# Two-layer hybrid decoder: SSD, mLSTM, paged latent and cross attention

A Trainium2 kernel in raw Bass, and a series of changes to it. Each change is traced through the code, then its result is given.

The kernel runs DEPTH = 2 layers over 256 prompt tokens and NB = 8 decode samples, with one instruction stream per engine inside a hardware loop over the layers. Weight chunks arrive through a two-slot `ring` that the Pool queue fills, with `slot_in` and `slot_free` passing each slot between Pool and TensorE. For every decode sample, TensorE transposes latent pages into bank 0 of `ps` (`turn`), ScalarE copies them to `latT` (`copy_pair`), and TensorE forms keys and scores from them (`keys`), which ScalarE squares and VectorE sums and turns into a softmax. Work on one sample overlaps the end of the sample before it, passed along as `before`. All ordering between engines is by counted semaphores: a `Signal` turns a layer and a count into a wait value, and `before` is an offset matched by increments made ahead of the loop.

## The inputs

The reference program's inputs, by name, type and shape:

~~~text
x_prompt: float32 [1, 256, 1024]
x_sample: float32 [8, 1, 1024]
mem_prompt: float32 [1, 256, 1024]
cache_mla_latent: float32 [2, 160, 128, 256]
cache_mla_krope: float32 [2, 160, 128, 64]
cache_mem_k: float32 [2, 8, 256, 4, 128]
cache_mem_v: float32 [2, 8, 256, 4, 128]
state_ssm: float32 [2, 8, 8, 64, 128]
state_ssm_conv: float32 [2, 8, 3, 1024]
state_mlstm_C: float32 [2, 8, 4, 128, 128]
state_mlstm_n: float32 [2, 8, 4, 128]
state_mlstm_m: float32 [2, 8, 4]
state_mlstm_conv: float32 [2, 8, 3, 512]
page_table: int32 [8, 16]
norm_g: float32 [2, 1024]
w_in: float32 [2, 1024, 5328]
conv_a_w: float32 [2, 4, 1024]
conv_a_b: float32 [2, 1024]
dt_bias: float32 [2, 8]
a_log: float32 [2, 8]
d_skip: float32 [2, 8]
ssd_norm_g: float32 [2, 512]
conv_b_w: float32 [2, 4, 512]
conv_b_b: float32 [2, 512]
w_mq: float32 [2, 4, 128, 128]
w_mk: float32 [2, 4, 128, 128]
w_mv: float32 [2, 4, 128, 128]
b_i: float32 [2, 4]
b_f: float32 [2, 4]
ml_norm_g: float32 [2, 512]
q_norm_g: float32 [2, 384]
kv_norm_g: float32 [2, 256]
w_uq: float32 [2, 384, 4, 192]
w_uk: float32 [2, 256, 4, 128]
w_uv: float32 [2, 256, 4, 128]
qn_nope_g: float32 [2, 128]
qn_rope_g: float32 [2, 64]
kn_nope_g: float32 [2, 128]
kn_rope_g: float32 [2, 64]
mem_norm_g: float32 [2, 1024]
w_mem_k: float32 [2, 1024, 512]
w_mem_v: float32 [2, 1024, 512]
xk_norm_g: float32 [2, 128]
xq_norm_g: float32 [2, 128]
w_out: float32 [2, 2048, 1024]
final_norm_g: float32 [1024]
~~~

## The kernel

This version passes the check below. Parts that the changes do not touch are left out, as marked.

~~~python
import math
from contextlib import ExitStack
import numpy as np
import concourse.bass as bass
from concourse import mybir
from concourse.alu_op_type import AluOpType as ALU
F32 = mybir.dt.float32
ACT = mybir.ActivationFunctionType
AXX = mybir.AxisListType.X
P = 128
DEPTH, D_MODEL, SEQ, NB = 2, 1024, 256, 8
T = SEQ + NB
KT = D_MODEL // P
HEADS = 4
SSD_HEADS, SSD_W = 8, 64
ROPE = 64
Q_TILES, KV_TILES = 3, 2
PAGES, PAGE, POOL = 16, 128, 160
MEM = 256
EPS = 1e-6
NEG = -1.0e30
MLA_SCALE = (P + ROPE) ** -0.5
X_SCALE = P ** -0.5
K_SCALE = P ** -0.5
CONV, GATE, KR, CQ, CKV, XQ, OG, Z = 0, 12, 13, 14, 17, 19, 23, 27
IN_TILES = 43
CT = 12
OUT_TILES, MIX_TILES = 8, 16
NORMS = 10
IN_CHUNKS = (IN_TILES + 1) // 2
FILL = IN_TILES // 4
C_NORM, C_CW, C_CB, C_SSD, C_ML, C_Q, C_KV = 0, 8, 56, 68, 72, 76, 79
C_QNN, C_QNR, C_KNN, C_KNR, C_MEM, C_XK, C_XQ, C_D = 81, 82, 83, 84, 85, 93, 94, 95
C_FIN, C_DTB, C_ALOG, C_BI, C_BF, C_M0, C_N0, C_ST = 99, 107, 108, 109, 110, 111, 119, 151
N_PAR = C_ST + CT * 3 * NB
K_ID, K_ONE, K_MASK, K_TRI, K_ROT, K_COS, K_SIN, K_SEL, K_EXP, K_EPS = (
    0, 128, 392, 776, 1160, 1224, 1488, 1752, 2776, 3288)
N_CST = 3289
SLOT = 2048
CHUNKS = 38
R_MK, R_MV, R_UQ, R_MLQK, R_MLV, R_OUT = 22, 24, 26, 28, 29, 30
ROWS = 2048
ROW_B, ROW_C, ROW_K, ROW_Q, ROW_X = 0, 256, 512, 1024, 1536
class Signal:
    def __init__(self, sem, per_layer, before=0):
        self.sem, self.per_layer, self.before = sem, per_layer, before
    def __call__(self, l, n):
        return self.sem, l * self.per_layer + (n + self.before)
def build(nc, d):
    ctx = ExitStack()
    with ctx:
        def sb(name, shape, dt=F32):
            return ctx.enter_context(nc.sbuf_tensor(name, shape, dt))
        def sig(name, per_layer=1, before=0):
            return Signal(ctx.enter_context(nc.semaphore(name)), per_layer, before)
# ... lines 56 to 71 left out
        QR = sb("QR", [ROPE, HEADS + 1, T])
# ... lines 73 to 95 left out
        ps = ctx.enter_context(nc.psum_tensor("ps", [P, 8, 512], F32))
# ... lines 97 to 133 left out
        conv_a, conv_d, xc_ready, z_ready = sig("conv_tap3"), sig("conv_done"), sig("xc_ready"), sig("z_ready")
        g_raw, g_neg, g_log, g_scan, g_exp, g_wend, g_pe, g_out = (
            sig(f"gates_{x}") for x in ("raw", "neg", "log", "scan", "exp", "wend", "mm", "out"))
        conv_saved = sig("conv_saved", 16)
        m_sq, m_ss, m_rs = sig("mem_squares"), sig("mem_sums"), sig("mem_rstd")
        mem_ready = sig("mem_ready")
        n_in = sig("norm_in", 4)
        n_sq, n_ss, n_rs, n_out = (sig(f"norm_{x}", NORMS) for x in ("squares", "sums", "rstd", "out"))
        mv_mm, mv_out, lv_mm, lv_out = sig("memv_mm"), sig("memv_out"), sig("latv_mm"), sig("latv_out")
        r_mm, r_out = sig("rot_mm"), sig("rot_out")
        s_mm, s_max, s_exp, s_p, s_t, s_pt, s_y, s_o = (
            sig(f"att_{x}", 8) for x in ("scores", "max", "exp", "prob", "probT", "probT_sb", "y", "out"))
        pre_in, pre_mm, pre_out, pre_row = sig("pre_in"), sig("pre_mm", 3), sig("pre_out"), sig("pre_rows", 2)
        tok_mm, tok_act, tok_dve = sig("tok_mm", 7), sig("tok_act", 4), sig("tok_dve", 3)
# ... lines 148 to 152 left out
        fin_mm, fin_out, fin_saved = sig("fin_mm"), sig("fin_out"), sig("fin_saved", 48)
        rows_saved = sig("rows_saved", 16)
        lat_in = [sig("lat0_in", 16 * 32 * 4), sig("lat1_in", 16 * 32 * 4)]
        mk_in, mv_in, rows_in = sig("memk_in", 16 * NB), sig("memv_in", 16 * NB), sig("rows_in", 16 * NB)
        st_in = [sig("state0_in", 32 * 4), sig("state1_in", 32 * 4)]
        st_saved = [sig("state0_saved", 32 * 4, 32), sig("state1_saved", 32 * 4, 32)]
        t_mm, t_sb, pair_mm = sig("latT", 8 * NB), sig("latT_sb", 8 * NB, 1), sig("pair_mm", 8 * NB, 2)
        k_mm, k_sq, k_red = sig("key_mm", PAGES * NB), sig("key_squares", PAGES * NB, 4), sig("key_sums", PAGES * NB, 2)
        k_rs, mx_in, mx_all, s_sub = sig("key_rstd", NB), sig("max_in", NB, 2), sig("max_all", NB), sig("shifted", NB)
        p_exp, p_sum, cx_mm, cx_out = sig("probs", NB), sig("prob_sums", NB), sig("context", NB, 2), sig("context_out", NB, 2)
        rows_used, memk_used, decayed, st_new = (
            sig("rows_used", NB), sig("memk_used", NB), sig("decayed", NB), sig("state_new", NB))
        ns_in, uv_mm, a_ready = sig("nstate_in"), sig("uv_mm"), sig("sample_out")
# ... lines 166 to 171 left out
        def _(sp):
            sp.dma_start(cst[:, :], d["cst"]).then_inc(first.sem, 16)
            sp.dma_start(memn, d["memT"]).then_inc(first.sem, 16)
            sp.dma_start(xT[:, :, :], d["xT"]).then_inc(first.sem, 16)
            sp.dma_start(pages[:, :], d["pages"]).then_inc(first.sem, 16)
            sp.wait_ge(first.sem, 64)
            def one(name, i):
                return d[name][bass.ds(i, 1)].rearrange("o p n -> p (o n)")
            def load_pages(l, b, u):
                sp.wait_ge(*cx_mm(l, b - 1))
                for j in range(PAGES):
                    page = sp.value_load(pages[0:1, bass.ds(l * (NB * PAGES) + (b * PAGES + j), 1)],
                                         min_val=0, max_val=DEPTH * POOL - 1)
                    sp.dma_start(latb[u][:, j, :], one("lat", page)).then_inc(lat_in[u].sem, 16)
                    half = ROPE * (j // 8)
                    sp.dma_start(kr[half:half + ROPE, u, j % 8, :], one("krope", page)).then_inc(lat_in[u].sem, 16)
            def load_states(l, b, u, k):
                sp.wait_ge(*st_saved[u](l, 32 * k))
                sp.dma_start(states[:, u, 0, :], one("ssm", l * NB + b)).then_inc(st_in[u].sem, 16)
                sp.dma_start(states[:, u, 1, :], one("mlC", l * NB + b)).then_inc(st_in[u].sem, 16)
            def load_rows(l, b):
                if type(b) is not int or b:
                    sp.wait_ge(*memk_used(l, b))
                sp.dma_start(memk, one("memk", l * NB + b)).then_inc(mk_in.sem, 16)
                if type(b) is not int or b:
                    sp.wait_ge(*rows_used(l, b))
                sp.dma_start(rows[:, :], d["rowscr"][bass.ds(b, 1), :].rearrange("o n -> (o n)")
                             .partition_broadcast(P)).then_inc(rows_in.sem, 16)
                if type(b) is not int or b:
                    sp.wait_ge(*cx_mm(l, b))
                sp.dma_start(uT[:, 1024:2048], one("memv", l * NB + b)).then_inc(mv_in.sem, 16)
            with sp.Fori(0, DEPTH) as l:
# ... lines 204 to 218 left out
                sp.wait_ge(*mv_out(l, 1))
                sp.dma_start(one("o_mv", l), A1[:, 1024:2048]).then_inc(kv_saved.sem, 16)
                sp.wait_ge(*n_out(l, 4))
                sp.dma_start(d["o_lat"][bass.ds(l, 1)].rearrange("o p c t -> p (o c) t"),
                             pt[:, CKV:CKV + 2, :]).then_inc(saved.sem, 16)
                sp.wait_ge(*r_out(l, 1))
                sp.dma_start(one("o_kr", l), QR[:, HEADS, :]).then_inc(saved.sem, 16)
                sp.wait_ge(*g_scan(l, 1))
                sp.dma_start(one("o_m", l), mT[0:4, :]).then_inc(saved.sem, 16)
                sp.wait_ge(*pre_row(l, 2))
                sp.dma_start(d["rowscr"], rows[0:NB, :]).then_inc(rows_saved.sem, 16)
                sp.wait_ge(*rows_saved(l, 16))
                load_rows(l, 0)
                sp.wait_ge(*fin_out(l, 1))
                sp.dma_start(one("o_ssm", l), scr[:, 0:512]).then_inc(fin_saved.sem, 16)
                sp.dma_start(one("o_C", l), scr[:, 512:1024]).then_inc(fin_saved.sem, 16)
                sp.dma_start(one("o_n", l), scr[0:1, 1024:1536]).then_inc(fin_saved.sem, 16)
                load_pages(l, 1, 1)
                load_states(l, 1, 1, 0)
# ... lines 238 to 243 left out
                sp.wait_ge(*ns_in(l, 1))
                sp.dma_start(one("o_ns", l), par[:, C_N0:C_N0 + 32]).then_inc(saved.sem, 16)
                sp.wait_ge(*saved(l, 80))
                sp.wait_ge(*conv_saved(l, 16))
                sp.wait_ge(*fin_saved(l, 48))
                sp.sem_inc(layer_free.sem, 1)
            sp.wait_ge(f_out.sem, 1)
            sp.dma_start(d["o_y"], u3).then_inc(y_saved.sem, 16)
            sp.wait_ge(y_saved.sem, 16)
        @block.gpsimd
        def _(pool):
            def chunk(l, n, u, wide=2048):
                pool.wait_ge(*slot_free(l, n - 1))
                weights = d["weights"][bass.ds(pool.snap(CHUNKS * l + n), 1)].rearrange("o p n -> p (o n)")
                pool.dma_start(ring[:, u, 0:wide], weights[:, 0:wide]).then_inc(slot_in[u].sem, 16)
            with pool.Fori(0, DEPTH) as l:
                with pool.Fori(0, R_UQ // 2) as i:
                    for u in range(2):
                        chunk(l, 2 * i + u, u)
                for u in range(2):
                    chunk(l, R_UQ + u, u, 1152)
                for u in range(2):
                    chunk(l, R_MLQK + u, u, 1024)
                for u in range(2):
                    chunk(l, R_OUT + u, u)
                with pool.Fori(0, NB // 2) as i:
                    for u in range(2):
                        b = 2 * i + u
                        pool.wait_ge(*st_in[u](l, 32 * i + 32))
                        pool.wait_ge(*g_out(l, 1))
                        for s, factor in ((0, da[:, :, :]), (1, gb[:, 0])):
                            st = states[:, u, s, :].rearrange("p (h n) -> p h n", h=4)
                            f = factor[:, bass.ds(b, 1), :].rearrange("p o h -> p (o h)").unsqueeze(2).broadcast_to([P, 4, P])
                            ins = nc.gpsimd.tensor_tensor(st, st, f, ALU.mult)
                        ins.then_inc(decayed.sem, 1)
                        pool.wait_ge(*mx_in(l, b + 1))
                        nc.gpsimd.tensor_tensor(sm[:, u, 56:64], sm[:, u, 0:8], ones[:, 0:8], ALU.mult)
                        pool.drain()
                        nc.gpsimd.partition_all_reduce(sm[:, u, 8:16], sm[:, u, 56:64], P, bass.bass_isa.ReduceOp.max
                                                       ).then_inc(mx_all.sem, 1)
                with pool.Fori(1, OUT_TILES // 2) as i:
                    for c in range(2):
                        chunk(l, 2 * i + (R_OUT + c), c)
        @block.tensor
        def _(pe):
            mm = nc.tensor.matmul
            def slot(l, n):
                pe.wait_ge(*slot_in[n % 2](l, 16 * (n // 2 + 1)))
                return ring[:, n % 2, :]
            def tile_mm(l, m, u, a, bank):
                w = ring[:, u, a * 1024:(a + 1) * 1024].rearrange("p (k m) -> p k m", k=KT)
                for k in range(KT):
                    last = mm(ps[:, bank, 0:T], w[:, k, :], u3[:, k, :], start=k == 0, stop=k == KT - 1)
                last.then_inc(pj_mm.sem, 1)
                return last
            def sums(l, k, tiles, each, width, rows_=P):
                pe.wait_ge(*n_sq(l, k + 1))
                if k:
                    pe.wait_ge(*n_rs(l, k))
                for bank in range(tiles // each):
                    for j in range(each):
                        last = mm(ps[:, 4 + bank, 0:width], ones[0:rows_, :], nsq[0:rows_, bank * each + j, 0:width],
                                  start=j == 0, stop=j == each - 1)
                last.then_inc(n_ss.sem, 1)
            def scores(l, h):
                x = h < 4
                if h >= 2:
                    pe.wait_ge(*s_max(l, h - 1))
                for q in range(2):
                    out = ps[:, h % 2, q * 256:(q + 1) * 256]
                    tokens = slice(q * P, (q + 1) * P)
                    if x:
                        last = mm(out, pt[:, XQ + h, tokens], mkT[:, h, :], start=True, stop=True)
                    else:
                        mm(out, qn[:, h - 4, tokens], kn[:, h - 4, 0:SEQ], start=True, stop=False)
                        last = mm(out, QR[:, h - 4, tokens], QR[:, HEADS, 0:SEQ], start=False, stop=True)
                last.then_inc(s_mm.sem, 1)
            def masked(l, item):
                if item >= 2:
                    pe.wait_ge(*st_out(l, item - 1))
                k, q = (xc[:, 4 + item], xc[:, 6 + item]) if item < 2 else (mlk[:, item - 2], mlq[:, item - 2])
                mm(ps[:, 6 + item % 2, 0:256], k[:, 0:P], q[:, 0:256], start=True, stop=True)
                mm(ps[:, 6 + item % 2, 256:384], k[:, P:256], q[:, P:256], start=True, stop=True
                   ).then_inc(st_mm.sem, 1)
            def spread(l, n):
                if n >= 2:
                    pe.wait_ge(*seg_out(l, n - 1))
                if n >= 10:
                    pe.wait_ge(*em_out(l, n - 9))
                h, row = (n, acum[:, 0:SEQ]) if n < 8 else (n - 8, nmx[0:4, 0:SEQ])
                k = 8 if n < 8 else 4
                sel = cst[0:k, K_SEL + h * P:K_SEL + (h + 1) * P]
                last = mm(ps[:, n % 2, 0:256], sel, row, start=True, stop=True)
                if n >= 8:
                    last = mm(ps[:, n % 2, 256:512], sel, mT[0:4, 0:SEQ], start=True, stop=True)
                last.then_inc(bc_mm.sem, 1)
# ... lines 340 to 355 left out
            def turn(l, b, u, g):
                pe.wait_ge(*t_sb(l, 8 * b + g))
                for q in range(2):
                    for c in range(2):
                        last = nc.tensor.transpose(ps[:, 0, (2 * q + c) * P:(2 * q + c + 1) * P],
                                                   latb[u][:, 2 * g + q, c * P:(c + 1) * P], ident)
                last.then_inc(t_mm.sem, 1)
            def keys(l, b, u, g):
                if g < 7:
                    turn(l, b, u, g + 1)
                pe.wait_ge(*t_sb(l, 8 * b + (g + 1)))
                col = lambda t, *i: t[i[0], bass.ds(b, 1), i[1]]
                for q in range(2):
                    j = 2 * g + q
                    pe.wait_ge(*k_sq(l, PAGES * b + (j - 3)))
                    for c in range(2):
                        last = mm(ps[:, 1 + j % 4, :], latT[:, g % 2, q, c, :], wsm[:, 0, c * 512:(c + 1) * 512],
                                  start=c == 0, stop=c == 1)
                    last.then_inc(k_mm.sem, 1)
                    at = 4 * j
                    for c in range(2):
                        last = mm(ps[:, 5 + u, at:at + 4], latT[:, g % 2, q, c, :],
                           qabs[:, bass.ds(b, 1), c, :].rearrange("p o h -> p (o h)"), start=c == 0, stop=c == 1)
                    if j < 8:
                        last = mm(ps[:, 5 + u, 64 + 8 * j:72 + 8 * j], kr[:, u, j, :],
                                  qrs[:, bass.ds(b, 1), :].rearrange("p o h -> p (o h)"), start=True, stop=True)
                last.then_inc(pair_mm.sem, 1)
            def context(l, b, u):
                pe.wait_ge(*p_sum(l, b + 1))
                pe.wait_ge(*cx_out(l, b - 1))
                pe.wait_ge(*mv_in(l, 16 * b + 16))
                at = 32 * u
                mm(ps[:, 7, at:at + 8], ones, sm[:, u, 16:24], start=True, stop=True)
                for c in range(2):
                    for j in range(PAGES):
                        mm(ps[:, 7, at + 8 + 4 * c:at + 12 + 4 * c], latb[u][:, j, c * P:(c + 1) * P], prob[:, u, j, :],
                           start=j == 0, stop=j == PAGES - 1)
                for h in range(HEADS):
                    for m in range(2):
                        last = mm(ps[:, 7, at + 16 + h:at + 17 + h], memv[:, m, h * P:(h + 1) * P],
                                  probx[:, u, m, h:h + 1], start=m == 0, stop=m == 1)
                last.then_inc(cx_mm.sem, 1)
            def sample(l, b, u, before):
                if before is not None:
                    pe.wait_ge(*mx_in(l, b - 1))
                turn(l, b, u, 0)
                for g in range(8):
                    keys(l, b, u, g)
                    if g == 4 and before is not None:
                        context(l, before, 1 - u)
# ... lines 406 to 413 left out
            with pe.Fori(0, DEPTH) as l:
# ... lines 415 to 419 left out
                with pe.Fori(0, FILL) as i:
                    for u in range(2):
                        pe.wait_ge(*u_ready(l, 1))
                        pe.wait_ge(*slot_in[u](l, 16 * i + 16))
                        for a in range(2):
                            pe.wait_ge(*(pj_dve if a else pj_act)(l, 2 * i + (u - 1)))
                            tile_mm(l, None, u, a, 2 * u + a)
                        pe.drain().then_inc(slot_free.sem, 1)
                for m in range(4 * FILL, IN_TILES):
                    if m % 2 == 0:
# ... lines 430 to 432 left out
                    if m % 2 or m == IN_TILES - 1:
                        pe.drain().then_inc(slot_free.sem, 1)
                pe.wait_ge(*g_wend(l, 1))
                for m in range(2):
# ... lines 437 to 449 left out
                for c in range(2):
                    w = slot(l, R_MK + c).rearrange("p (h k m) -> p h k m", h=2, k=KT)
                    for h in range(2):
                        for k in range(KT):
                            last = mm(ps[:, 2 * c + h, 0:MEM], w[:, h, k, :], memn[:, k, :], start=k == 0, stop=k == KT - 1)
                    last.then_inc(slot_free.sem, 1)
                pe.drain().then_inc(n_in.sem, 1)
                for c in range(2):
                    w = slot(l, R_MV + c).rearrange("p (k n) -> p k n", k=4)
                    for m in range(2):
                        for k in range(4):
                            last = mm(ps[:, 4 + m, :], memn[:, 4 * c + k, m * P:(m + 1) * P], w[:, k, :],
                                      start=c == 0 and k == 0, stop=c == 1 and k == 3)
                    last.then_inc(slot_free.sem, 1)
                pe.drain().then_inc(mv_mm.sem, 1)
                pe.wait_ge(*mv_out(l, 1))
                pe.wait_ge(*g_out(l, 1))
                sums(l, 0, 4, 1, MEM)
                sums(l, 1, 4, 1, T)
                sums(l, 2, 3, 3, T)
                sums(l, 3, 2, 2, T)
                sums(l, 4, 1, 1, T, ROPE)
                pe.wait_ge(*n_out(l, 3))
                for h in range(HEADS):
                    w = slot(l, R_UQ + h // 2)[:, 0:1152].rearrange("p (h k m) -> p h k m", h=2, k=Q_TILES)
                    for k in range(Q_TILES):
                        last = mm(ps[:, h, 0:T], w[:, h % 2, k, 0:P], pt[:, CQ + k, :], start=k == 0, stop=k == Q_TILES - 1)
                last.then_inc(n_in.sem, 1)
                sums(l, 5, 4, 1, T)
                pe.wait_ge(*n_out(l, 6))
                for h in range(HEADS):
                    w = ring[:, h // 2, 0:1152].rearrange("p (h k m) -> p h k m", h=2, k=Q_TILES)
                    for k in range(Q_TILES):
                        last = mm(ps[0:ROPE, h, 0:T], w[:, h % 2, k, P:P + ROPE], pt[:, CQ + k, :],
                                  start=k == 0, stop=k == Q_TILES - 1)
                last.then_inc(n_in.sem, 1)
                pe.drain().then_inc(slot_free.sem, 2)
                sums(l, 6, 4, 1, T, ROPE)
                pe.wait_ge(*n_out(l, 7))
                pe.wait_ge(*wsm_in(l, 16))
                for h in range(HEADS):
                    for c in range(2):
                        last = mm(ps[:, h, 0:T], wsm[:, 0, c * 512 + h * P:c * 512 + (h + 1) * P], pt[:, CKV + c, :],
                                  start=c == 0, stop=c == 1)
                last.then_inc(n_in.sem, 1)
                sums(l, 7, 4, 1, T)
                pe.wait_ge(*n_out(l, 8))
                for m in range(2):
                    for c in range(2):
                        last = mm(ps[:, 5 + m, :], pt[:, CKV + c, m * P:(m + 1) * P], wsm[:, 1, c * 512:(c + 1) * 512],
                                  start=c == 0, stop=c == 1)
                last.then_inc(lv_mm.sem, 1)
                for h in range(HEADS + 1):
                    last = mm(ps[0:ROPE, h, 0:T], cst[0:ROPE, K_ROT:K_ROT + ROPE], QR[:, h, :], start=True, stop=True)
                last.then_inc(r_mm.sem, 1)
                pe.wait_ge(*r_out(l, 1))
                pe.wait_ge(*lv_out(l, 1))
                scores(l, 0)
                for h in range(8):
                    if h < 7:
                        scores(l, h + 1)
# ... lines 511 to 532 left out
                mm(ps[:, 6, 64:96], ones, pre[:, 1, :], start=True, stop=False)
                mm(ps[:, 6, 64:96], ones[0:ROPE, :], pre[0:ROPE, 2, :], start=False, stop=True).then_inc(pre_mm.sem, 1)
                for h in range(HEADS):
                    last = mm(ps[0:NB, 7, h * P:(h + 1) * P], pt[:, XQ + h, SEQ:T], ident, start=True, stop=True)
# ... lines 537 to 546 left out
                last.then_inc(tok_mm.sem, 1)
                for m in range(2):
                    for h in range(HEADS):
                        last = mm(ps[:, 4 + m, h * P:(h + 1) * P], xc[:, 8 + h, m * P:(m + 1) * P], wq[:, 1, h, :],
                                  start=True, stop=True)
                last.then_inc(tok_mm.sem, 1)
                pe.drain().then_inc(slot_free.sem, 1)
                wvl = slot(l, R_MLV)[:, 0:512].rearrange("p (h m) -> p h m", h=4)
                pe.wait_ge(*tok_act(l, 2))
                for m in range(2):
                    for h in range(HEADS):
                        last = mm(ps[:, m, h * P:(h + 1) * P], pt[:, 8 + h, m * P:(m + 1) * P], wvl[:, h, :],
                                  start=True, stop=True)
# ... lines 560 to 568 left out
                        last = nc.tensor.transpose(ps[:, 4, m * 256 + h * P:m * 256 + (h + 1) * P],
                                                   xc[:, 4 + h, m * P:(m + 1) * P], ident)
                last.then_inc(tok_mm.sem, 1)
                for h in range(HEADS):
                    last = mm(ps[:, 7, h * NB:(h + 1) * NB], wvl[:, h, :], pt[:, 8 + h, SEQ:T], start=True, stop=True)
                last.then_inc(tok_mm.sem, 1)
                pe.drain().then_inc(slot_free.sem, 1)
                pe.wait_ge(*tok_dve(l, 2))
                for bank, tiles in ((0, xc[:, 4:8, :]), (1, mlk), (2, mlq)):
                    for h in range(4):
                        last = mm(ps[0:NB, bank, h * P:(h + 1) * P], tiles[:, h, SEQ:T], ident, start=True, stop=True)
                last.then_inc(pre_mm.sem, 1)
                pe.wait_ge(*tok_act(l, 4))
# ... lines 582 to 629 left out
                with pe.Fori(0, OUT_TILES // 2) as i:
                    for c in range(2):
# ... lines 632 to 637 left out
                        last.then_inc(o_mm.sem, 1)
                        pe.drain().then_inc(slot_free.sem, 1)
                pe.drain().then_inc(layer_free.sem, 1)
            pe.wait_ge(f_sq.sem, 1)
# ... lines 642 to 645 left out
        def _(act):
            fn = nc.scalar.activation
            def rstd(out, sums_, n):
                fn(out, sums_, ACT.Ln, bias=eps, scale=1.0 / n)
                act.drain()
                return fn(out, out, ACT.Exp, scale=-0.5)
            def norm(l, k, src, banks, n, width, rows_=P):
                if k:
                    act.wait_ge(*n_ss(l, k))
                tiles = src.shape[1]
                fn(nsq[0:rows_, 0:tiles, 0:width], src, ACT.Square).then_inc(n_sq.sem, 1)
                act.wait_ge(*n_ss(l, k + 1))
                if k:
                    act.wait_ge(*n_out(l, k))
                rstd(nrs[:, 0:banks, 0:width], ps[:, 4:4 + banks, 0:width], n).then_inc(n_rs.sem, 1)
            def probs(l, h):
                act.wait_ge(*s_max(l, h + 1))
                for q in range(2):
                    last = fn(att[:, h % 2, q, :], att[:, h % 2, q, :], ACT.Exp, bias=sm[:, h % 2, q:q + 1],
                              accum_out=sm[:, h % 2, 2 + q:3 + q])
                last.then_inc(s_exp.sem, 1)
            def copy_pair(l, b, g):
                act.wait_ge(*t_mm(l, 8 * b + (g + 1)))
                act.wait_ge(*pair_mm(l, 8 * b + (g - 1)))
                fn(latT[:, g % 2], ps[:, 0, :], ACT.Copy).then_inc(t_sb.sem, 1)
            def square(l, b, j):
                n = PAGES * b + j
                act.wait_ge(*k_mm(l, n + 1))
                act.wait_ge(*k_red(l, n - 1))
                fn(sqd[:, j % 2, :], ps[:, 1 + j % 4, :], ACT.Square).then_inc(k_sq.sem, 1)
            def key_roots(l, b, u):
                act.wait_ge(*k_red(l, PAGES * b + PAGES))
                rstd(ssq[:, u], ssq[:, u], P).then_inc(k_rs.sem, 1)
            def exps(l, b, u):
                act.wait_ge(*s_sub(l, b + 1))
                fn(prob[:, u], prob[:, u], ACT.Exp, scale=MLA_SCALE)
                fn(probx[:, u], probx[:, u], ACT.Exp, scale=X_SCALE)
                fn(sm[:, u, 24:28], sm[:, u, 24:28], ACT.Exp, scale=MLA_SCALE).then_inc(p_exp.sem, 1)
            def save_states(l, b, u):
                act.wait_ge(*st_new(l, b + 1))
                for s, name in ((0, "o_ssm_s"), (1, "o_C_s")):
                    act.dma_start(d[name][bass.ds(l * NB + b, 1)].rearrange("o p n -> p (o n)"), states[:, u, s, :]
                                  ).then_inc(st_saved[u].sem, 16)
            def sample(l, b, u, before):
                copy_pair(l, b, 0)
                if before is not None:
                    save_states(l, before, 1 - u)
                    key_roots(l, before, 1 - u)
                for g in range(8):
                    if g < 7:
                        copy_pair(l, b, g + 1)
                    square(l, b, 2 * g)
                    square(l, b, 2 * g + 1)
                    if g == 2 and before is not None:
                        exps(l, before, 1 - u)
            act.sem_inc(pj_act.sem, 2)
            act.sem_inc(t_sb.sem, 1)
            act.sem_inc(k_sq.sem, 4)
            act.wait_ge(m_ss.sem, 1)
            rstd(rsm[:, :], ps[:, 0, 0:MEM], D_MODEL).then_inc(m_rs.sem, 1)
            with act.Fori(0, DEPTH) as l:
                act.wait_ge(*layer_free(l, 0))
                act.wait_ge(*x_ss(l, 1))
                rstd(nrs[:, 0, :], ps[:, 4, 0:T], D_MODEL).then_inc(x_rs.sem, 1)
                with act.Fori(0, FILL) as i:
                    for u in range(2):
# ... lines 712 to 714 left out
                for m in (40, 42):
                    act.wait_ge(*pj_mm(l, m + 1))
                    fn(pt[:, m, :], ps[:, m % 4, 0:T], ACT.Copy).then_inc(pj_act.sem, 1)
                act.drain()
                act.wait_ge(*pj_dve(l, 21))
                act.wait_ge(*par_in(l, 16))
                fn(gdt[:, :], pt[0:8, GATE, :], ACT.Copy)
                fn(li[0:4, :], pt[32:36, GATE, :], ACT.Copy)
                fn(lf[0:4, :], pt[64:68, GATE, :], ACT.Copy).then_inc(g_raw.sem, 1)
                for c in range(CT):
                    last = fn(xc[:, c, 0:SEQ], pt[:, c, 0:SEQ], ACT.Identity, bias=par[:, C_CB + c:C_CB + c + 1],
# ... lines 726 to 801 left out
        def _(dve):
            tt, ts, stt = nc.vector.tensor_tensor, nc.vector.tensor_scalar, nc.vector.scalar_tensor_tensor
            red, copy = nc.vector.tensor_reduce, nc.vector.tensor_copy
            def col(i, k=P):
                return par[0:k, i:i + 1]
            def over(ap, n, axis=2):
                v = ap.unsqueeze(axis)
                shape = list(v.shape)
                shape[axis] = n
                return v.broadcast_to(shape)
            def at_b(t, b):
                return t[:, bass.ds(b, 1), :].rearrange("p o h -> p (o h)")
            def seg(l, n):
                dve.wait_ge(*bc_mm(l, n + 1))
                if n >= 2:
                    dve.wait_ge(*ry_mm(l, n - 1))
                c, op = (n, ALU.subtract) if n < 8 else (24 + n - 8, ALU.add)
                ts(dec[:, n % 2, 0:256], ps[:, n % 2, 0:256], cols[:, 0, c:c + 1], 0.0, op, ALU.min)
                ts(dec[:, n % 2, 256:384], ps[:, n % 2, P:256], cols[:, 1, c:c + 1], 0.0, op, ALU.min
                   ).then_inc(seg_out.sem, 1)
# ... lines 822 to 840 left out
            def key_sum(l, b, u, j):
                dve.wait_ge(*k_sq(l, PAGES * b + (j + 1)))
                red(ssq[:, u, j, :], sqd[:, j % 2, :].rearrange("p (h n) -> p h n", h=4), AXX, ALU.add
                    ).then_inc(k_red.sem, 1)
# ... lines 845 to 868 left out
            def mem_scores(l, b, u):
                dve.wait_ge(*mk_in(l, 16 * b + 16))
                k = memk.rearrange("p (m n) -> p m n", m=2)
                tt(k, k, over(rows[:, ROW_X:ROW_X + 512], 2, 1), ALU.mult)
                dve.drain()
                red(sx[:, u].rearrange("p m h -> p (m h)"), memk.rearrange("p (a n) -> p a n", a=8), AXX, ALU.add
                    ).then_inc(memk_used.sem, 1)
            def softmax_max(l, b, u):
                dve.wait_ge(*k_rs(l, b + 1))
                dve.wait_ge(*pair_mm(l, 8 * b + 8))
                raw = ps[:, 5 + u, 0:64].rearrange("p (j h) -> p j h", h=4)
                rot = ps[:, 5 + u, 64:128].rearrange("p (j a h) -> p a j h", a=2, h=4)
                tt(prob[:, u], raw, ssq[:, u], ALU.mult)
                dve.drain()
                s = prob[:, u].rearrange("p (a j) h -> p a j h", a=2)
                tt(s, rot, s, ALU.add)
                dve.drain()
                red(sm[:, u, 0:4], prob[:, u].rearrange("p j h -> p h j"), AXX, ALU.max)
                red(sm[:, u, 4:8], sx[:, u].rearrange("p m h -> p h m"), AXX, ALU.max).then_inc(mx_in.sem, 1)
            def softmax_shift(l, b, u):
                dve.wait_ge(*mx_all(l, b + 1))
                tt(sm[:, u, 8:12], sm[:, u, 8:12], at_b(scur, b), ALU.max)
                dve.drain()
                tt(prob[:, u], prob[:, u], over(sm[:, u, 8:12], PAGES, 1), ALU.subtract)
                tt(probx[:, u], sx[:, u], over(sm[:, u, 12:16], 2, 1), ALU.subtract)
                tt(sm[:, u, 24:28], at_b(scur, b), sm[:, u, 8:12], ALU.subtract).then_inc(s_sub.sem, 1)
            def softmax_sum(l, b, u):
                dve.wait_ge(*p_exp(l, b + 1))
                red(sm[:, u, 16:20], prob[:, u].rearrange("p j h -> p h j"), AXX, ALU.add)
                red(sm[:, u, 20:24], probx[:, u].rearrange("p m h -> p h m"), AXX, ALU.add).then_inc(p_sum.sem, 1)
            def context_out(l, b, u):
# ... lines 900 to 911 left out
                tt(ctxall[:, :, :, bass.ds(b, 1)].rearrange("p c h o -> p c (h o)"), t, over(sm[:, u, 32:36], 2, 1), ALU.mult)
                tt(at_b(ysd, b), ps[:, 7, at + 16:at + 20], sm[:, u, 36:40], ALU.mult).then_inc(cx_out.sem, 1)
            def sample(l, b, u, before):
                if before is not None:
                    softmax_max(l, before, 1 - u)
                for j in range(PAGES):
                    key_sum(l, b, u, j)
                    if before is not None:
                        if j == 2:
                            softmax_shift(l, before, 1 - u)
                        if j == 7:
                            softmax_sum(l, before, 1 - u)
                        if j == 13:
                            context_out(l, before, 1 - u)
                    if j == 9:
                        dve.wait_ge(*rows_in(l, 16 * b + 16))
                        mem_scores(l, b, u)
                    if j == 11:
                        dve.wait_ge(*decayed(l, b + 1))
                        update(l, b, u, 0)
                    if j == 14:
                        update(l, b, u, 1).then_inc(rows_used.sem, 1)
# ... lines 934 to 945 left out
            with dve.Fori(0, DEPTH) as l:
# ... lines 947 to 1066 left out
                def att_out(h):
                    dve.wait_ge(*s_y(l, h + 1))
                    z = pt[:, Z + 12 + h if h < 4 else Z + 8 + h - 4, 0:SEQ]
                    tt(z, ps[:, 4 + h % 2, 0:SEQ], z, ALU.mult).then_inc(s_o.sem, 1)
# ... lines 1071 to 1115 left out
                def mask(item):
                    dve.wait_ge(*st_mm(l, item + 1))
                    tt(stm[:, item % 2, :], ps[:, 6 + item % 2, 0:384], tri, ALU.mult).then_inc(st_out.sem, 1)
# ... lines 1119 to 1167 left out
                tt(xc[:, 8:12, :], xc[:, 8:12, :], pt[:, OG:OG + 4, :], ALU.mult).then_inc(a_ready.sem, 1)
                dve.wait_ge(*n_rs(l, 9))
                for c in range(4):
                    last = stt(pt[:, Z + c, :], xc[:, c, :], col(C_SSD + c), nrs[:, c // 2, :], ALU.mult, ALU.mult)
                last.then_inc(n_out.sem, 1)
                for c in range(4):
                    ts(xc[:, 8 + c, :], xc[:, 8 + c, :], col(C_ML + c), None, ALU.mult) if False else None
                dve.wait_ge(*n_rs(l, 10))
                for c in range(4):
                    stt(xc[:, 8 + c, :], xc[:, 8 + c, :], col(C_ML + c), nrs[:, c, :], ALU.mult, ALU.mult)
# ... lines 1178 to 1187 left out
            dve.wait_ge(f_rs.sem, 1)
            for k in range(KT):
                last = stt(u3[:, k, :], xT[:, k, :], col(C_FIN + k), nrs[:, 0, :], ALU.mult, ALU.mult)
            last.then_inc(f_out.sem, 1)
INS = dict(
    cst=(P, N_CST), xT=(P, KT, T), memT=(P, KT, MEM), pages=(1, DEPTH * NB * PAGES),
    par=(DEPTH, P, N_PAR), wsm=(DEPTH, P, 3072), weights=(DEPTH * CHUNKS, P, SLOT),
    lat=(DEPTH * POOL, P, 256), krope=(DEPTH * POOL, ROPE, P),
    memk=(DEPTH * NB, P, 1024), memv=(DEPTH * NB, P, 1024),
    ssm=(DEPTH * NB, P, 512), mlC=(DEPTH * NB, P, 512))
OUTS = dict(
    o_y=(P, KT, T), o_lat=(DEPTH, P, 2, T), o_kr=(DEPTH, ROPE, T), o_mk=(DEPTH, P, 1024), o_mv=(DEPTH, P, 1024),
    o_ssm=(DEPTH, P, 512), o_conv=(DEPTH, P, CT, T - SEQ + 3), o_conv_old=(DEPTH, P, CT * 3 * NB),
    o_C=(DEPTH, P, 512), o_n=(DEPTH, 1, 512), o_m=(DEPTH, 4, T), o_ssm_s=(DEPTH * NB, P, 512),
    o_C_s=(DEPTH * NB, P, 512), o_ns=(DEPTH, P, 32))
def constants():
# ... lines 1204 to 1220 left out
    c[0:ROPE, K_COS:K_COS + T] = np.tile(np.cos(ang), (2, 1))
    c[0:ROPE, K_SIN:K_SIN + T] = np.tile(np.sin(ang), (2, 1))
# ... lines 1223 to 1227 left out
def lay_in(x):
    x = {k: np.asarray(v) for k, v in x.items()}
    L = DEPTH
    def tiles(a):
        return np.swapaxes(a.reshape(*a.shape[:-1], -1, P), -1, -2)
    def rows_(a, n=P):
        out = np.zeros((*a.shape[:-1], n, 1), np.float32)
        out[..., :a.shape[-1], 0] = a
        return out
    def cols_pad(a):
        out = np.zeros((L, P, a.shape[-1]), np.float32)
        out[:, :a.shape[1]] = a
        return out
# ... lines 1241 to 1265 left out
        w, np.cumsum([2048, 1024, 8, 512, 4, 4, 512, 384, 256, 64]).tolist(), axis=-1)
    gate = np.zeros((L, D_MODEL, P), np.float32)
    gate[..., 0:8], gate[..., 32:36], gate[..., 64:68] = dt, ig, fg
    krp = np.concatenate([krp, np.zeros((L, D_MODEL, P - ROPE), np.float32)], -1)
    w = np.concatenate([xbc, xm, gate, krp, cq, ckv, xq, og, z], -1)
    w = np.concatenate([w, np.zeros((L, D_MODEL, P), np.float32)], -1)
    w_in = w.reshape(L, KT, P, IN_CHUNKS, 2, P).transpose(0, 3, 2, 4, 1, 5)
    mk = x["w_mem_k"].reshape(L, KT, P, 2, 2, P).transpose(0, 3, 2, 4, 1, 5)
    mv = x["w_mem_v"].reshape(L, 2, 4, P, 512).transpose(0, 1, 3, 2, 4)
    uq = x["w_uq"].reshape(L, 3, P, 2, 2, 192).transpose(0, 3, 2, 4, 1, 5)
    ml = np.stack([x["w_mq"], x["w_mk"], x["w_mv"], np.zeros_like(x["w_mv"])], 1)
    ml = ml.reshape(L, 2, 2, 4, P, P).transpose(0, 1, 4, 2, 3, 5)
    out = x["w_out"].reshape(L, MIX_TILES, P, OUT_TILES, P).transpose(0, 3, 2, 1, 4)
    weights = np.zeros((L, CHUNKS, P, SLOT), np.float32)
    first = 0
    for part, chunks in ((w_in, IN_CHUNKS), (mk, 2), (mv, 2), (uq, 2), (ml, 2), (out, OUT_TILES)):
        part = part.reshape(L, chunks, P, -1)
        weights[:, first:first + chunks, :, :part.shape[-1]] = part
        first += chunks
    d["weights"] = weights.reshape(L * CHUNKS, P, SLOT)
    d["lat"] = x["cache_mla_latent"].reshape(-1, P, 256)
    d["krope"] = x["cache_mla_krope"].reshape(-1, P, ROPE).swapaxes(1, 2)
    d["memk"] = x["cache_mem_k"].reshape(-1, P, 1024)
    d["memv"] = x["cache_mem_v"].reshape(-1, P, 1024)
    d["ssm"] = x["state_ssm"].reshape(L * NB, 4, P, P).swapaxes(1, 2).reshape(-1, P, 512)
    d["mlC"] = x["state_mlstm_C"].reshape(L * NB, 4, P, P).swapaxes(1, 2).reshape(-1, P, 512)
    return {k: np.ascontiguousarray(v) for k, v in d.items()}
def lay_out(r):
    L = DEPTH
# ... lines 1295 to 1314 left out
def program():
    import concourse.bacc as bacc
    nc = bacc.Bacc("TRN2", target_bir_lowering=False, num_devices=1)
    d = {}
    for name, shape in INS.items():
        dt = mybir.dt.int32 if name == "pages" else F32
        d[name] = nc.dram_tensor("in_" + name, shape, dt, kind="ExternalInput").ap()
    for name, shape in OUTS.items():
        d[name] = nc.dram_tensor(name, shape, F32, kind="ExternalOutput").ap()
    d["rowscr"] = nc.dram_tensor("rowscr", (NB, ROWS), F32, kind="Internal").ap()
    build(nc, d)
    return nc
def kernel(**inputs):
    from concourse.bass_utils import run_bass_kernel_spmd
    r = run_bass_kernel_spmd(program(), [{"in_" + k: v for k, v in lay_in(inputs).items()}], core_ids=[0])
    return lay_out(r.results[0])
~~~

## The check

Each version is built for the chip and then run in the instruction-level simulator with its race detector on. The run must end, and the outputs must be finite and agree with the reference within bounds. A version can fail by a data race (a PSUM bank conflict among them), a semaphore race, a deadlock, NaN or inf, wrong values, a read of memory that it has not written, or a refusal by the build. The simulator fills memory that was never written with NaN and refuses most reads of bytes that still belong to an earlier tile.

## Change 1, to the kernel above

~~~diff
--- before.py
+++ after.py
@@ -689,7 +689,6 @@
             def sample(l, b, u, before):
                 copy_pair(l, b, 0)
                 if before is not None:
-                    save_states(l, before, 1 - u)
                     key_roots(l, before, 1 - u)
                 for g in range(8):
                     if g < 7:
@@ -699,7 +698,7 @@
                     if g == 2 and before is not None:
                         exps(l, before, 1 - u)
             act.sem_inc(pj_act.sem, 2)
-            act.sem_inc(t_sb.sem, 1)
+            act.sem_inc(t_sb.sem, 2)
             act.sem_inc(k_sq.sem, 4)
             act.wait_ge(m_ss.sem, 1)
             rstd(rsm[:, :], ps[:, 0, 0:MEM], D_MODEL).then_inc(m_rs.sem, 1)
~~~

The change drops the save_states call from the ScalarE sample function and raises the initial increment of t_sb from 1 to 2. Two things are to be checked: whether each t_sb wait in turn and keys still implies that the copy_pair it stands for has finished, and whether st_saved reaches every count that load_states waits for, with o_ssm_s and o_C_s written for all samples.

`sig("latT_sb", 8 * NB, 1)` adds 1 to each count waited for, and ScalarE's starting increment of `t_sb` is now 2, so every wait stands for one copy fewer. In layer 0 with `b` = 0, `turn` for `g` = 1 asks for 2, which is there before any copy. `turn` for `g` = 0 ends and raises `t_mm` to 1, which lets `copy_pair` read `ps[:, 0, :]`. TensorE meanwhile enters `keys`, passes the wait in `turn(l, b, u, g + 1)` and transposes into the same bank 0. No other semaphore orders the two. The Trainium skill's page "PSUM — Partial Sum Buffer" says the chip does not arbitrate two engines on one bank and quadrant. `keys` for `g` = 0 also asks for only 2, so it can read `latT` before the copy.

Each `save_states` adds 2 * 16 = 32 to `st_saved[u]` and writes `o_ssm_s` and `o_C_s`. Without the call, samples handed on as `before` do neither. That is a second fault, but it concerns a sample already past its copies, while bank 0 is contested in the first two turns.

Verdict: it fails with a data race.

Result: the version failed with a data race.

~~~text
PsumBankConflict: PSUM bank conflict (core 0): Activation READ(ps) and the earlier PE WRITE(ps) both use PSUM bank 0, partitions 0-31, and nothing orders them: the earlier instruction is PE instruction #727 and engine Activation is only synchronized with PE instructions through #723. Two engines may not access one 2048-byte PSUM bank within the same 32-partition quadrant at the same time, reads included and whether or not their bytes overlap (here partitions 0-127 on PE and 0-127 on Activation): the bank is one single-ported RAM per partition and the hardware does not arbitrate. On trn2 the NEFF runs to completion and NRT reports TRAINIUM_NC_ERROR_TYPE_PSUM_COLLISION (NRT_EXEC_COMPLETED_WITH_ERR, code 1004), a colliding read can return corrupted data and a colliding Activation or DVE write is mostly dropped; measured for every pairing of a PE write, an Activation read or write and a DVE read or write in one block, clean across quadrants and across banks. Order the two with a semaphore wait, or put them on different banks. (neuron-cc's scheduler fences such pairs, in a pass concourse does not run; Tile serializes the accesses to each PSUM bank.)
[cut]
~~~

## Change 2, to the kernel above

~~~diff
--- before.py
+++ after.py
@@ -369,15 +369,15 @@
                     j = 2 * g + q
                     pe.wait_ge(*k_sq(l, PAGES * b + (j - 3)))
                     for c in range(2):
-                        last = mm(ps[:, 1 + j % 4, :], latT[:, g % 2, q, c, :], wsm[:, 0, c * 512:(c + 1) * 512],
+                        last = mm(ps[:, 2 + j % 4, :], latT[:, g % 2, q, c, :], wsm[:, 0, c * 512:(c + 1) * 512],
                                   start=c == 0, stop=c == 1)
                     last.then_inc(k_mm.sem, 1)
-                    at = 4 * j
+                    at = 128 * u + 4 * j
                     for c in range(2):
-                        last = mm(ps[:, 5 + u, at:at + 4], latT[:, g % 2, q, c, :],
+                        last = mm(ps[:, 6, at:at + 4], latT[:, g % 2, q, c, :],
                            qabs[:, bass.ds(b, 1), c, :].rearrange("p o h -> p (o h)"), start=c == 0, stop=c == 1)
                     if j < 8:
-                        last = mm(ps[:, 5 + u, 64 + 8 * j:72 + 8 * j], kr[:, u, j, :],
+                        last = mm(ps[:, 6, 128 * u + 64 + 8 * j:128 * u + 72 + 8 * j], kr[:, u, j, :],
                                   qrs[:, bass.ds(b, 1), :].rearrange("p o h -> p (o h)"), start=True, stop=True)
                 last.then_inc(pair_mm.sem, 1)
             def context(l, b, u):
@@ -667,7 +667,7 @@
             def copy_pair(l, b, g):
                 act.wait_ge(*t_mm(l, 8 * b + (g + 1)))
                 act.wait_ge(*pair_mm(l, 8 * b + (g - 1)))
-                fn(latT[:, g % 2], ps[:, 0, :], ACT.Copy).then_inc(t_sb.sem, 1)
+                fn(latT[:, g % 2], ps[:, g % 2, :], ACT.Copy).then_inc(t_sb.sem, 1)
             def square(l, b, j):
                 n = PAGES * b + j
                 act.wait_ge(*k_mm(l, n + 1))
~~~

The change moves the key matmuls to banks 2 to 5 of ps, puts both score halves in bank 6 at an offset of 128 * u, and makes copy_pair read bank g % 2. Two things are to be checked: whether copy_pair reads the bank that turn wrote for that g, and whether square and softmax_max read the banks and columns that keys writes.

`turn` still writes only bank 0, and `t_sb` still holds each `turn` behind the previous copy. `copy_pair` now reads `ps[:, g % 2, :]`: bank 0 for even `g`, but bank 1 for odd `g`, which neither `turn` nor `keys` writes. `latT[:, 1]` therefore takes leftovers. That is a fault of values, which counts only when outputs are compared after the run.

Key matmul `j` writes bank `2 + j % 4`, while `square` still reads `1 + j % 4`. With `k_sq`'s offset of 4 and its starting increment of 4, matmul `j` of sample 0 waits for `j - 3` squares. Matmul 5 writes bank 3 after squares 0 and 1; square 2 reads bank 3. TensorE has also waited for copy 2 by then, but ScalarE issues copy 2 ahead of square 2, so that proves nothing about square 2. The write and the read can meet in bank 3, a collision in the PSUM page of the Trainium skill.

`softmax_max` still reads bank `5 + u` although the scores moved to bank 6. It waits for all eight pairs, so it comes later.

Verdict: it fails with a data race.

Result: the version failed with a data race.

~~~text
PsumBankConflict: PSUM bank conflict (core 0): PE WRITE(ps) and the earlier Activation READ(ps) both use PSUM bank 3, partitions 0-31, and nothing orders them: the earlier instruction is Activation instruction #130 and engine PE is only synchronized with Activation instructions through #129. Two engines may not access one 2048-byte PSUM bank within the same 32-partition quadrant at the same time, reads included and whether or not their bytes overlap (here partitions 0-127 on Activation and 0-127 on PE): the bank is one single-ported RAM per partition and the hardware does not arbitrate. On trn2 the NEFF runs to completion and NRT reports TRAINIUM_NC_ERROR_TYPE_PSUM_COLLISION (NRT_EXEC_COMPLETED_WITH_ERR, code 1004), a colliding read can return corrupted data and a colliding Activation or DVE write is mostly dropped; measured for every pairing of a PE write, an Activation read or write and a DVE read or write in one block, clean across quadrants and across banks. Order the two with a semaphore wait, or put them on different banks. (neuron-cc's scheduler fences such pairs, in a pass concourse does not run; Tile serializes the accesses to each PSUM bank.)
[cut]
~~~

## Change 3, to the kernel above

~~~diff
--- before.py
+++ after.py
@@ -252,20 +252,24 @@
             sp.wait_ge(y_saved.sem, 16)
         @block.gpsimd
         def _(pool):
-            def chunk(l, n, u, wide=2048):
+            def one(name, i):
+                return d[name][bass.ds(i, 1)].rearrange("o p n -> p (o n)")
+            def chunk(l, n, u, name, i, dst):
                 pool.wait_ge(*slot_free(l, n - 1))
-                weights = d["weights"][bass.ds(pool.snap(CHUNKS * l + n), 1)].rearrange("o p n -> p (o n)")
-                pool.dma_start(ring[:, u, 0:wide], weights[:, 0:wide]).then_inc(slot_in[u].sem, 16)
+                pool.dma_start(dst, one(name, pool.snap(i()))).then_inc(slot_in[u].sem, 16)
             with pool.Fori(0, DEPTH) as l:
-                with pool.Fori(0, R_UQ // 2) as i:
+                with pool.Fori(0, FILL) as i:
                     for u in range(2):
-                        chunk(l, 2 * i + u, u)
+                        chunk(l, 2 * i + u, u, "w_in", lambda: IN_CHUNKS * l + (2 * i + u), ring[:, u, :])
                 for u in range(2):
-                    chunk(l, R_UQ + u, u, 1152)
-                for u in range(2):
-                    chunk(l, R_MLQK + u, u, 1024)
-                for u in range(2):
-                    chunk(l, R_OUT + u, u)
+                    chunk(l, 20 + u, u, "w_in", lambda: IN_CHUNKS * l + (20 + u), ring[:, u, :])
+                for n, name, wide in ((R_MK, "w_mk", 2048), (R_MV, "w_mv", 2048), (R_UQ, "w_uq", 1152)):
+                    for c in range(2):
+                        chunk(l, n + c, c, name, lambda: 2 * l + c, ring[:, c, 0:wide])
+                for c in range(2):
+                    chunk(l, R_MLQK + c, c, "w_ml", lambda: 2 * l + c, ring[:, c, 0:1024])
+                for c in range(2):
+                    chunk(l, R_OUT + c, c, "w_out", lambda: OUT_TILES * l + c, ring[:, c, :])
                 with pool.Fori(0, NB // 2) as i:
                     for u in range(2):
                         b = 2 * i + u
@@ -283,7 +287,7 @@
                                                        ).then_inc(mx_all.sem, 1)
                 with pool.Fori(1, OUT_TILES // 2) as i:
                     for c in range(2):
-                        chunk(l, 2 * i + (R_OUT + c), c)
+                        chunk(l, 2 * i + (R_OUT + c), c, "w_out", lambda: OUT_TILES * l + (2 * i + c), ring[:, c, :])
         @block.tensor
         def _(pe):
             mm = nc.tensor.matmul
@@ -1191,7 +1195,9 @@
             last.then_inc(f_out.sem, 1)
 INS = dict(
     cst=(P, N_CST), xT=(P, KT, T), memT=(P, KT, MEM), pages=(1, DEPTH * NB * PAGES),
-    par=(DEPTH, P, N_PAR), wsm=(DEPTH, P, 3072), weights=(DEPTH * CHUNKS, P, SLOT),
+    par=(DEPTH, P, N_PAR), wsm=(DEPTH, P, 3072), w_in=(DEPTH * IN_CHUNKS, P, 2048),
+    w_mk=(2 * DEPTH, P, 2048), w_mv=(2 * DEPTH, P, 2048), w_uq=(2 * DEPTH, P, 1152),
+    w_ml=(2 * DEPTH, P, 1024), w_out=(OUT_TILES * DEPTH, P, 2048),
     lat=(DEPTH * POOL, P, 256), krope=(DEPTH * POOL, ROPE, P),
     memk=(DEPTH * NB, P, 1024), memv=(DEPTH * NB, P, 1024),
     ssm=(DEPTH * NB, P, 512), mlC=(DEPTH * NB, P, 512))
@@ -1269,20 +1275,14 @@
     krp = np.concatenate([krp, np.zeros((L, D_MODEL, P - ROPE), np.float32)], -1)
     w = np.concatenate([xbc, xm, gate, krp, cq, ckv, xq, og, z], -1)
     w = np.concatenate([w, np.zeros((L, D_MODEL, P), np.float32)], -1)
-    w_in = w.reshape(L, KT, P, IN_CHUNKS, 2, P).transpose(0, 3, 2, 4, 1, 5)
-    mk = x["w_mem_k"].reshape(L, KT, P, 2, 2, P).transpose(0, 3, 2, 4, 1, 5)
-    mv = x["w_mem_v"].reshape(L, 2, 4, P, 512).transpose(0, 1, 3, 2, 4)
-    uq = x["w_uq"].reshape(L, 3, P, 2, 2, 192).transpose(0, 3, 2, 4, 1, 5)
+    d["w_in"] = w.reshape(L, KT, P, IN_CHUNKS, 2, P).transpose(0, 3, 2, 4, 1, 5).reshape(L * IN_CHUNKS, P, 2048)
+    wk = x["w_mem_k"].reshape(L, KT, P, 2, 2, P).transpose(0, 3, 2, 4, 1, 5)
+    d["w_mk"] = wk.reshape(2 * L, P, 2048)
+    d["w_mv"] = x["w_mem_v"].reshape(L, 2, 4, P, 512).transpose(0, 1, 3, 2, 4).reshape(2 * L, P, 2048)
+    d["w_uq"] = x["w_uq"].reshape(L, 3, P, 2, 2, 192).transpose(0, 3, 2, 4, 1, 5).reshape(2 * L, P, 1152)
     ml = np.stack([x["w_mq"], x["w_mk"], x["w_mv"], np.zeros_like(x["w_mv"])], 1)
-    ml = ml.reshape(L, 2, 2, 4, P, P).transpose(0, 1, 4, 2, 3, 5)
-    out = x["w_out"].reshape(L, MIX_TILES, P, OUT_TILES, P).transpose(0, 3, 2, 1, 4)
-    weights = np.zeros((L, CHUNKS, P, SLOT), np.float32)
-    first = 0
-    for part, chunks in ((w_in, IN_CHUNKS), (mk, 2), (mv, 2), (uq, 2), (ml, 2), (out, OUT_TILES)):
-        part = part.reshape(L, chunks, P, -1)
-        weights[:, first:first + chunks, :, :part.shape[-1]] = part
-        first += chunks
-    d["weights"] = weights.reshape(L * CHUNKS, P, SLOT)
+    d["w_ml"] = ml.reshape(L, 2, 2, 4, P, P).transpose(0, 1, 4, 2, 3, 5).reshape(2 * L, P, 1024)
+    d["w_out"] = x["w_out"].reshape(L, MIX_TILES, P, OUT_TILES, P).transpose(0, 3, 2, 1, 4).reshape(-1, P, 2048)
     d["lat"] = x["cache_mla_latent"].reshape(-1, P, 256)
     d["krope"] = x["cache_mla_krope"].reshape(-1, P, ROPE).swapaxes(1, 2)
     d["memk"] = x["cache_mem_k"].reshape(-1, P, 1024)
~~~

The change replaces the packed weights tensor with six tensors, and chunk now takes a tensor name, a lambda for the row index, and a destination in ring. Two things are to be checked: whether each lambda yields the row that belongs to chunk n when chunk calls it, and whether the new lay_in reshapes give every row the column order that the tensor engine's views of ring expect.

`chunk` calls `i()` in its own body, during the loop pass that made the lambda, so `c`, `u` and the loop registers hold that pass's values. The chunk numbers run 0 to 19 from FILL = 10 passes, then 20 and 21, then 22, 24, 26, 28 and 30 each with `c` = 0 and 1, then 32 to 37. That is 38 chunks, 19 per slot, with the parity of `n` equal to the slot. Each waits on `slot_free(l, n - 1)`. Rows are `22 * l + n` in `w_in`, `2 * l + c` in the four two-chunk tensors and `8 * l + 0..7` in `w_out`.

A `w_in` row holds 2 x 8 x 128 = 2048 columns, as `tile_mm` splits it by `a`, `k`, `m`. `w_mk` is `h`, `k`, `m`; `w_mv` is 4 x 512, viewed `(k n)`; `w_uq` is 2 x 3 x 192 = 1152, viewed `(h k m)`. `w_ml` is 2 x 4 x 128 = 1024, with the input `x["w_mv"]` in the first 512 columns of chunk 29, where `wvl` reads. `w_out` is 16 x 128. Each row's width equals its destination's.

Verdict: it passes the check.

Result: the version passed the check.

## Change 4, on top of change 3

~~~diff
--- before.py
+++ after.py
@@ -457,7 +457,7 @@
                         for k in range(KT):
                             last = mm(ps[:, 2 * c + h, 0:MEM], w[:, h, k, :], memn[:, k, :], start=k == 0, stop=k == KT - 1)
                     last.then_inc(slot_free.sem, 1)
-                pe.drain().then_inc(n_in.sem, 1)
+                pe.sem_inc(n_in.sem, 1)
                 for c in range(2):
                     w = slot(l, R_MV + c).rearrange("p (k n) -> p k n", k=4)
                     for m in range(2):
@@ -465,7 +465,7 @@
                             last = mm(ps[:, 4 + m, :], memn[:, 4 * c + k, m * P:(m + 1) * P], w[:, k, :],
                                       start=c == 0 and k == 0, stop=c == 1 and k == 3)
                     last.then_inc(slot_free.sem, 1)
-                pe.drain().then_inc(mv_mm.sem, 1)
+                pe.sem_inc(mv_mm.sem, 1)
                 pe.wait_ge(*mv_out(l, 1))
                 pe.wait_ge(*g_out(l, 1))
                 sums(l, 0, 4, 1, MEM)
@@ -487,7 +487,7 @@
                         last = mm(ps[0:ROPE, h, 0:T], w[:, h % 2, k, P:P + ROPE], pt[:, CQ + k, :],
                                   start=k == 0, stop=k == Q_TILES - 1)
                 last.then_inc(n_in.sem, 1)
-                pe.drain().then_inc(slot_free.sem, 2)
+                pe.sem_inc(slot_free.sem, 2)
                 sums(l, 6, 4, 1, T, ROPE)
                 pe.wait_ge(*n_out(l, 7))
                 pe.wait_ge(*wsm_in(l, 16))
@@ -498,14 +498,14 @@
                 last.then_inc(n_in.sem, 1)
                 sums(l, 7, 4, 1, T)
                 pe.wait_ge(*n_out(l, 8))
+                for h in range(HEADS + 1):
+                    last = mm(ps[0:ROPE, h, 0:T], cst[0:ROPE, K_ROT:K_ROT + ROPE], QR[:, h, :], start=True, stop=True)
+                last.then_inc(r_mm.sem, 1)
                 for m in range(2):
                     for c in range(2):
                         last = mm(ps[:, 5 + m, :], pt[:, CKV + c, m * P:(m + 1) * P], wsm[:, 1, c * 512:(c + 1) * 512],
                                   start=c == 0, stop=c == 1)
                 last.then_inc(lv_mm.sem, 1)
-                for h in range(HEADS + 1):
-                    last = mm(ps[0:ROPE, h, 0:T], cst[0:ROPE, K_ROT:K_ROT + ROPE], QR[:, h, :], start=True, stop=True)
-                last.then_inc(r_mm.sem, 1)
                 pe.wait_ge(*r_out(l, 1))
                 pe.wait_ge(*lv_out(l, 1))
                 scores(l, 0)
@@ -554,7 +554,7 @@
                         last = mm(ps[:, 4 + m, h * P:(h + 1) * P], xc[:, 8 + h, m * P:(m + 1) * P], wq[:, 1, h, :],
                                   start=True, stop=True)
                 last.then_inc(tok_mm.sem, 1)
-                pe.drain().then_inc(slot_free.sem, 1)
+                pe.sem_inc(slot_free.sem, 1)
                 wvl = slot(l, R_MLV)[:, 0:512].rearrange("p (h m) -> p h m", h=4)
                 pe.wait_ge(*tok_act(l, 2))
                 for m in range(2):
@@ -576,7 +576,7 @@
                 for h in range(HEADS):
                     last = mm(ps[:, 7, h * NB:(h + 1) * NB], wvl[:, h, :], pt[:, 8 + h, SEQ:T], start=True, stop=True)
                 last.then_inc(tok_mm.sem, 1)
-                pe.drain().then_inc(slot_free.sem, 1)
+                pe.sem_inc(slot_free.sem, 1)
                 pe.wait_ge(*tok_dve(l, 2))
                 for bank, tiles in ((0, xc[:, 4:8, :]), (1, mlk), (2, mlq)):
                     for h in range(4):
~~~

The change replaces five pe.drain().then_inc calls with pe.sem_inc and issues the r_mm matmuls before the lv_mm matmuls. Two things are to be checked: whether n_in and mv_mm rise only after the matmuls whose ps banks their waiters read have completed, and whether slot_free rises only after the matmuls reading that slot of ring have completed.

The `R_MK` loop writes banks 0 to 3 of `ps` through `2 * c + h`, and the increments on its matmuls go only to `slot_free`. `n_in` is what lets ScalarE square those four banks into `nsq`, which `sums(l, 0, 4, 1, MEM)` adds up. Its increment sat on `pe.drain()`, which waits for the engine to go idle; now it is a bare `pe.sem_inc`. The PSUM page of the Trainium skill says semaphore operations run on the sequencer, which waits only until earlier instructions are dispatched. So `n_in` can rise with the matmuls still in flight, and the Square reads bank 0 while TensorE writes it. `mv_mm` has the same fault for banks 4 and 5, later in TensorE's program.

The `slot_free` increments for `R_MK` and `R_MV` stay on matmuls and mark completion. Those after the `w_uq` matmuls, after `wq` and after `wvl` become `pe.sem_inc`, so Pool's `chunk` may overwrite a slot of `ring` still being read. These stand behind the memory keys, so bank 0 is met first.

Verdict: it fails with a data race.

Result: the version failed with a data race.

~~~text
PsumBankConflict: PSUM bank conflict (core 0): Activation READ(ps) and the earlier PE WRITE(ps) both use PSUM bank 0, partitions 0-31, and nothing orders them: the earlier instruction is PE instruction #390 and engine Activation is only synchronized with PE instructions through #360. Two engines may not access one 2048-byte PSUM bank within the same 32-partition quadrant at the same time, reads included and whether or not their bytes overlap (here partitions 0-127 on PE and 0-127 on Activation): the bank is one single-ported RAM per partition and the hardware does not arbitrate. On trn2 the NEFF runs to completion and NRT reports TRAINIUM_NC_ERROR_TYPE_PSUM_COLLISION (NRT_EXEC_COMPLETED_WITH_ERR, code 1004), a colliding read can return corrupted data and a colliding Activation or DVE write is mostly dropped; measured for every pairing of a PE write, an Activation read or write and a DVE read or write in one block, clean across quadrants and across banks. Order the two with a semaphore wait, or put them on different banks. (neuron-cc's scheduler fences such pairs, in a pass concourse does not run; Tile serializes the accesses to each PSUM bank.)
[cut]
~~~
